# A change to a kernel

A Trainium2 kernel in Tile. Each change is traced through the code before it is run; then its result is given, and at the end why.

## The inputs

From the reference program:

~~~python
D_MODEL = 1024
BATCH = 1
SEQ = 512
DEPTH = 1
CONV_WIDTH = 512
CONV_K = 31
HGRN_HEADS = 4
HGRN_DK = 128
HGRN_DV = 128
HGRN_KW = HGRN_HEADS * HGRN_DK
HGRN_VW = HGRN_HEADS * HGRN_DV
CHUNK = 64
MEM_LEN = 256
XA_HEADS = 4
XA_HEAD_DIM = D_MODEL // XA_HEADS
N_GROUPS = 4
EXPERTS_PER_GROUP = 8
N_EXPERTS = N_GROUPS * EXPERTS_PER_GROUP
TOP_K = 2
D_FF = 512
EPS = 1e-6
ROUTER_BIAS_SCALE = 0.01
_COLS = (CONV_WIDTH, CONV_WIDTH, HGRN_KW, HGRN_KW, HGRN_VW, HGRN_VW, D_MODEL, D_MODEL)
IN_COLS = sum(_COLS)
SPLITS = [sum(_COLS[:i]) for i in range(1, len(_COLS))]
kernel_name = 'hybrid_conv_hgrn2_xattn_hmoe_layer'
_drawn_inputs = setup_inputs
def setup_inputs(seed: int = 0) -> dict:
    key = jax.random.key(seed)
    ks = iter(jax.random.split(key, 32))
    def nrm(shape, fan_in):
        return jax.random.normal(next(ks), shape, jnp.float32) * (fan_in ** -0.5)
    def gain(shape):
        return 1.0 + 0.02 * jax.random.normal(next(ks), shape, jnp.float32)
    def small(shape, scale):
        return scale * jax.random.normal(next(ks), shape, jnp.float32)
    L = DEPTH
    return {
        'x': jax.random.normal(next(ks), (BATCH, SEQ, D_MODEL), jnp.float32),
        'mem': jax.random.normal(next(ks), (BATCH, MEM_LEN, D_MODEL), jnp.float32),
        'norm_mix_g': gain((L, D_MODEL)),
        'w_in': nrm((L, D_MODEL, IN_COLS), D_MODEL),
        'conv_w': nrm((L, CONV_K, CONV_WIDTH), CONV_K),
        'conv_b': small((L, CONV_WIDTH), 0.02),
        'conv_ln_g': gain((L, CONV_WIDTH)),
        'conv_ln_b': small((L, CONV_WIDTH), 0.02),
        'conv_w_out': nrm((L, CONV_WIDTH, D_MODEL), CONV_WIDTH),
        'hgrn_lb_logits': small((L + 1, HGRN_KW), 0.5),
        'hgrn_onorm_g': gain((L, HGRN_DV)),
        'hgrn_w_out': nrm((L, HGRN_VW, D_MODEL), HGRN_VW),
        'w_mix_out': nrm((L, D_MODEL, D_MODEL), D_MODEL),
        'norm_xa_g': gain((L, D_MODEL)),
        'norm_mem_g': gain((L, D_MODEL)),
        'xa_w_q': nrm((L, D_MODEL, D_MODEL), D_MODEL),
        'xa_w_k': nrm((L, D_MODEL, D_MODEL), D_MODEL),
        'xa_w_v': nrm((L, D_MODEL, D_MODEL), D_MODEL),
        'xa_w_o': nrm((L, D_MODEL, D_MODEL), D_MODEL),
        'norm_ffn_g': gain((L, D_MODEL)),
        'router_group_w': nrm((L, D_MODEL, N_GROUPS), D_MODEL),
        'router_group_b': small((L, N_GROUPS), ROUTER_BIAS_SCALE),
        'router_expert_w': nrm((L, D_MODEL, N_EXPERTS), D_MODEL),
        'router_expert_b': small((L, N_EXPERTS), ROUTER_BIAS_SCALE),
        'moe_w_gate': nrm((L, N_EXPERTS, D_MODEL, D_FF), D_MODEL),
        'moe_w_up': nrm((L, N_EXPERTS, D_MODEL, D_FF), D_MODEL),
        'moe_w_down': nrm((L, N_EXPERTS, D_FF, D_MODEL), D_FF),
        'final_norm_g': gain((D_MODEL,)),
    }
def setup_inputs(seed=0):
    import zlib
    import numpy as np
    out = dict(_drawn_inputs(seed))
    spreads = {}
    factors = {'norm_mix_g': 3.029,
     'conv_b': 2.827,
     'conv_ln_g': 12.345,
     'conv_ln_b': 14.28,
     'hgrn_onorm_g': 5.244,
     'norm_xa_g': 8.0,
     'norm_mem_g': 4.897,
     'router_group_b': 44.264,
     'router_expert_b': 38.504,
     'final_norm_g': 9.73,
     'norm_ffn_g': 8.0}
    for name, (base, spread) in spreads.items():
        noise = np.random.default_rng([zlib.crc32(name.encode()), seed]).standard_normal(out[name].shape)
        drawn = base * np.exp(spread * noise) if base else spread * noise
        out[name] = jnp.asarray(drawn.astype(out[name].dtype))
    for name, factor in factors.items():
        out[name] = (out[name] * factor).astype(out[name].dtype)
    return out
~~~

## The kernel

This version passes the check below. Parts that the changes do not touch are left out, as marked.

~~~python
from contextlib import ExitStack
import numpy as np
import concourse.bacc as bacc
import concourse.bass as bass
import concourse.tile as tile
from concourse import bass_utils, mybir
from concourse._compat import with_exitstack
from concourse.bass import ds
F32 = mybir.dt.float32
F32R = mybir.dt.float32r
BF16 = mybir.dt.bfloat16
I32 = mybir.dt.int32
U8 = mybir.dt.uint8
AF = mybir.ActivationFunctionType
OP = mybir.AluOpType
AX = mybir.AxisListType
PSUM = bass.MemoryType.PSUM
SP, ACT, DVE = mybir.EngineType.SP, mybir.EngineType.Activation, mybir.EngineType.DVE
EPS = 1e-6
BIG = 1e30
T = 512
D = 1024
NB = 4
# ... lines 24 to 53 left out
def pe_cost(out, kw):
    n = free_size(out)
    if kw.get("lhsT") is not None and kw["lhsT"].dtype == F32R:
        return 0.42 * n if n >= 256 else 213
    return 1.68 * n if kw.get("lhsT") is not None else 110
@with_exitstack
def tile_layer(ctx, tc, x, mem, norm_mix_g, w_in, conv_w, conv_b, conv_ln_g, conv_ln_b, conv_w_out,
# ... lines 61 to 63 left out
               out, dbg=None, upto=99):
# ... lines 65 to 67 left out
    V, S, G, PE = meters
    def dump(name, ap):
        if dbg and name in dbg:
            nc.sync.dma_start(out=dbg[name], in_=ap)
# ... lines 72 to 76 left out
    const = ctx.enter_context(tc.tile_pool(name="const", bufs=1))
    keep = ctx.enter_context(tc.tile_pool(name="keep", bufs=1))
    pool = ctx.enter_context(tc.tile_pool(name="pool", bufs=3))
    psum = ctx.enter_context(tc.tile_pool(name="psum", bufs=8, space=PSUM))
    ctx.enter_context(tc.manual_schedule())
    def unit(name, dt=F32):
        return pool.tile([128, 2048], dt, name=name, tag="u", bufs=16)
    def side(name):
        return pool.tile([128, 1024], F32, name=name, tag="x", bufs=2)
    def q4(name, dt=F32, tag="o"):
        return pool.tile([128, 1024], dt, name=name, tag=tag, bufs=4 if tag == "o" else 3)
    def bank(name):
        return psum.tile([128, 512], F32, name=name, tag="b")
    plan = []
    def plan_t(w, c0, ncols, nk):
        for c in range(c0, c0 + ncols, 256):
            for k in range(0, nk, 4):
                plan.append((w, k, 4, c, 256))
    def plan_n(w, c0, ncols):
        for c in range(c0, c0 + ncols, 512):
# ... lines 97 to 99 left out
    RAW, SPL, WIDE = 4, 3, 16
    extra = []
    def push_raw():
# ... lines 103 to 115 left out
        raw = pool.tile([128, 1024], F32, name="raw", tag="raw", bufs=2)
        nc.sync.dma_start(out=raw.rearrange("p (k c) -> p k c", k=nk),
                          in_=w[k * 128:(k + nk) * 128, c:c + n].rearrange("(k p) c -> p k c", p=128))
        raws.append(raw)
    def push_split(lo_eng=None):
# ... lines 121 to 125 left out
        raw = raws[i][:, i % 2 * 1024:][:, :1024] if i < WIDE else raws[i]
        S.copy(out=hi, in_=raw)
        (lo_eng or (V if i < WIDE and i % 2 else G)).tensor_tensor(out=lo, in0=raw, in1=hi.bitcast(F32), op=OP.subtract)
# ... lines 129 to 153 left out
    def step(t):
        try:
            t[1] = next(t[0]) or 0
# ... lines 157 to 160 left out
    def drain(t=None):
        while threads if t is None else t in threads:
# ... lines 163 to 171 left out
        PE.matmul(ps, lhsT=a[0], rhs=b[0], start=start, stop=False)
        PE.matmul(ps, lhsT=a[0], rhs=b[1], start=False, stop=False)
        PE.matmul(ps, lhsT=a[1], rhs=b[0], start=False, stop=stop)
    def gemm_t(ncols, nk, act, n, evac, parts=1, mid=None):
        for c in range(0, ncols, 256):
            pss = [bank("pt") for _ in range(2)]
# ... lines 178 to 203 left out
    def gemm_n(act, blocks, evac, stagger=False, mid=None):
        pss = [bank("pn") for _ in range(blocks)]
# ... lines 206 to 227 left out
    plan_t(xa_w_k, 0, D, 8)
    plan_n(xa_w_v, 0, D)
# ... lines 230 to 236 left out
    plan_t(w_in, 6 * 512, 2 * D, 8)
    plan_t(hgrn_w_out, 0, D, 4)
    plan_t(conv_w_out, 0, D, 4)
    plan_n(w_mix_out, 0, D)
    plan_t(xa_w_q, 0, D, 8)
    plan_n(xa_w_o, 0, D)
    xs = keep.tile([128, NB, D], F32, name="xs")
# ... lines 244 to 250 left out
    extra.append(lambda: nc.sync.dma_start(out=gmix, in_=norm_mix_g.to_broadcast([128, D])))
    for b in range(NB):
        extra.append(lambda b=b: nc.sync.dma_start(out=xs[:, b, :], in_=x[b * 128:(b + 1) * 128, :]))
    extra.append(lambda: done.add("x"))
    ca = q4("ca")
    cat = [0]
    def carve(n, dt=F32):
        a = ca[:, cat[0]:cat[0] + n]
        cat[0] += n
        assert cat[0] <= 1024
        return a
    tmp = unit("tmp")
    ones = tmp[:, 0:128]
    V.memset(ones, 1.0)
    rows, trows = tmp[:, 128:256], tmp[:, 256:384]
    G.memset(tmp[:, 128:384], 0.0)
    ident = const.tile([128, 128], F32, name="ident")
    G.affine_select(ident, ones, pattern=[[1, 128]], compare_op=OP.is_equal, fill=0.0, base=0,
                    channel_multiplier=-1)
    identr = const.tile([128, 128], F32R, name="identr")
    V.tensor_copy(out=identr, in_=ident)
    onesr = const.tile([128, 128], F32R, name="onesr")
    V.tensor_copy(out=onesr, in_=ones)
    st = const.tile([128, 96], F32, name="st")
    def rsqrt(ssq, y, t, n, iters=3):
        V.tensor_scalar(ssq, ssq, 1.0 / n, EPS, op0=OP.mult, op1=OP.add)
        V.tensor_scalar(y.bitcast(I32), ssq.bitcast(I32), 1, None, op0=OP.arith_shift_right)
        V.tensor_scalar(y.bitcast(I32), y.bitcast(I32), -1.0, float(0x5F3759DF), op0=OP.mult, op1=OP.add)
        for _ in range(iters):
# ... lines 280 to 285 stand in the diff
        hv, lv = ([t.rearrange("p (k t) -> p k t", k=4) for t in s] for s in (hi, lo))
        return hv, lv
    def taker(pair):
        return lambda k: (pair[0][k // 4][:, k % 4, :], pair[1][k // 4][:, k % 4, :])
    def transposed(src, k0, dst_h, dst_l):
        ps = bank("px")
        for k in range(4):
            PE.transpose(ps[:, k * 128:(k + 1) * 128], src[:, (k0 + k) * 128:(k0 + k + 1) * 128], ident)
        pv = ps.rearrange("p (k t) -> p k t", k=4)
        S.copy(out=dst_h, in_=pv)
        V.tensor_tensor(out=dst_l, in0=pv, in1=dst_h.bitcast(F32), op=OP.subtract)
    memT = [unit("memT", F32R).rearrange("p (k t) -> p k t", k=8) for _ in range(2)]
    gmem = tmp[:, 1152:1160]
    pg = bank("pg")
    PE.transpose(pg[:, :8], grow[:8, :128], ident[:8, :8])
    V.tensor_copy(out=gmem, in_=pg[:, :8])
    sq = [q4("sq") for _ in range(2)]
    S.activation(sq[0], memx[:, 0, :], AF.Square, accum_out=st[:, 64:65])
    push_split(V)
    for k in range(8):
        pk = bank("px")[:, :256]
        for b in range(2):
            PE.transpose(pk[:, b * 128:(b + 1) * 128], memx[:, b, k * 128:(k + 1) * 128], ident)
        S.activation(memT[0][:, k, :], pk, AF.Copy, scale=gmem[:, k:k + 1])
        V.scalar_tensor_tensor(memT[1][:, k, :], pk, gmem[:, k:k + 1], memT[0][:, k, :].bitcast(F32),
                               op0=OP.mult, op1=OP.subtract)
    S.activation(sq[1], memx[:, 1, :], AF.Square, accum_out=st[:, 65:66])
    rsqrt(st[:, 64:66], st[:, 66:68], st[:, 68:70], D)
    diag, rmem = (tmp[:, c:c + 256] for c in (1280, 1536))
    for b in range(2):
        V.tensor_scalar(diag[:, b * 128:(b + 1) * 128], ident, st[:, 66 + b:67 + b], None, op0=OP.mult)
    def act_m(k):
        return memT[0][:, k, :], memT[1][:, k, :]
    vec_at, at, small = {}, 0, []
    for name, ap, n in (("cb", conv_b[0], 4), ("lng", conv_ln_g[0], 4), ("lnb", conv_ln_b[0], 4),
                        ("lb0", hgrn_lb_logits[0], 4), ("lb1", hgrn_lb_logits[1], 4), ("on", hgrn_onorm_g[0], 1),
                        ("ffn", norm_ffn_g[0], 8)):
        small.append((rows[at:at + n, :], ap.rearrange("(r p) -> r p", p=128)))
        vec_at[name] = at
        at += n
    small.append((trows[:TAPS * 4, :], conv_w.rearrange("t (c p) -> (t c) p", p=128)))
    extra.append(lambda: [nc.sync.dma_start(out=a, in_=b) for a, b in small])
    vecs = carve(32)
    taps = carve(TAPS * 4)
    def vec(name, i, n=1):
        return vecs[:, vec_at[name] + i:vec_at[name] + i + n]
    hT = act_pair("h")
    act_h = taker(hT)
    fa = carve(12)
    hv = carve(8)
    masks = carve(256).bitcast(U8).rearrange("p (l t) -> p l t", l=8)
    reset = carve(256).bitcast(BF16)
# ... lines 338 to 344 stand in the diff
    br = const.tile([128, 36], F32, name="br")
    gfn = const.tile([128, 8], F32, name="gfn")
    Mb = const.tile([128, 4, 32], BF16, name="Mb")
    ids = const.tile([1, 32], I32, name="ids")
    PCo = const.tile([128, 4, 64], F32, name="PCo")
    tli = const.tile([1, 2 * NTL + 1], I32, name="tli")
    def prepare():
        yield from until("x")
        yield 20000
        for b in range(NB):
            sq = q4("sq")
            S.activation(sq, xs[:, b, :], AF.Square, accum_out=st[:, b:b + 1])
        rsqrt(st[:, 0:4], st[:, 4:8], st[:, 8:12], D)
        yield now() + 2500
        for b in range(NB):
            t = q4("xn")
            V.scalar_tensor_tensor(t, xs[:, b, :], st[:, 4 + b:5 + b], gmix, op0=OP.mult, op1=OP.mult)
            yield now()
            for k2 in range(2):
                sl = slice(b * 128, (b + 1) * 128)
                transposed(t, k2 * 4, hT[0][k2][:, :, sl], hT[1][k2][:, :, sl])
        yield
        pv = bank("pv")
        PE.transpose(pv[:, :128], rows, ident)
        PE.transpose(pv[:, 128:256], trows, ident)
        V.tensor_copy(out=vecs, in_=pv[:, :32])
        V.tensor_copy(out=taps, in_=pv[:, 128:128 + TAPS * 4])
        lbe = tmp[:, 384:400]
        V.tensor_tensor(out=lbe[:, 8:12], in0=vec("lb0", 0, 4), in1=vec("lb1", 0, 4), op=OP.max)
        V.tensor_tensor(out=lbe[:, 0:4], in0=vec("lb0", 0, 4), in1=lbe[:, 8:12], op=OP.subtract)
        V.tensor_tensor(out=lbe[:, 4:8], in0=vec("lb1", 0, 4), in1=lbe[:, 8:12], op=OP.subtract)
        S.activation(lbe[:, 0:8], lbe[:, 0:8], AF.Exp)
        V.tensor_tensor(out=lbe[:, 12:16], in0=lbe[:, 0:4], in1=lbe[:, 4:8], op=OP.add)
        V.reciprocal(lbe[:, 12:16], lbe[:, 12:16])
        V.scalar_tensor_tensor(fa[:, 0:4], lbe[:, 4:8], 0.5, lbe[:, 12:16], op0=OP.mult, op1=OP.mult)
        V.tensor_scalar(fa[:, 4:8], fa[:, 0:4], -1.0, None, op0=OP.mult)
        V.tensor_scalar(fa[:, 8:12], fa[:, 0:4], -1.0, 1.0, op0=OP.mult, op1=OP.add)
        V.tensor_scalar(hv[:, 0:4], vec("lng", 0, 4), 0.5, None, op0=OP.mult)
        V.tensor_scalar(hv[:, 4:8], vec("lnb", 0, 4), 0.5, None, op0=OP.mult)
        yield
        prow, pcol = tmp[:, 512:640].bitcast(I32), tmp[:, 640:768].bitcast(I32)
        G.iota(prow, pattern=[[1, 128]], base=0, channel_multiplier=0)
        G.iota(pcol, pattern=[[0, 128]], base=0, channel_multiplier=1)
        xr = tmp[:, 768:896].bitcast(I32)
        V.tensor_tensor(out=xr, in0=pcol, in1=prow, op=OP.bitwise_xor)
        V.tensor_tensor(out=trib, in0=prow, in1=pcol, op=OP.is_ge)
        caus, half = tmp[:, 896:1024], tmp[:, 1024:1152]
        V.tensor_tensor(out=caus, in0=prow, in1=pcol, op=OP.is_gt)
        yield
        for li, m in enumerate(LEVELS):
            V.scalar_tensor_tensor(half, xr, float(m), caus, op0=OP.is_ge, op1=OP.mult)
            V.scalar_tensor_tensor(masks[:, li, :], xr, float(2 * m), half, op0=OP.is_lt, op1=OP.mult)
        V.tensor_copy(out=masks[:, 7, :], in_=ident)
        V.memset(reset, 1.0)
        for b in range(NB):
            V.memset(reset[:, b * 128:b * 128 + 1], 0.0)
        yield
        nc.scalar.dma_start(out=wr[:, :, 0:4], in_=router_group_w[0].rearrange("(k p) e -> p k e", p=128))
        nc.scalar.dma_start(out=wr[:, :, 4:36], in_=router_expert_w[0].rearrange("(k p) e -> p k e", p=128))
        nc.scalar.dma_start(out=br[:, 0:4], in_=router_group_b.to_broadcast([128, 4]))
        nc.scalar.dma_start(out=br[:, 4:36], in_=router_expert_b.to_broadcast([128, 32]))
# ... lines 406 to 412 stand in the diff
    keyT = unit("keyT").rearrange("p (k t) -> p k t", k=8)
    valN = unit("valN").rearrange("p (b d) -> p b d", b=2)
    start_thread(prepare())
    def ev_key(i, ps):
        if i == 0:
            pr = bank("pr")
            PE.matmul(pr[:, :256], lhsT=ones, rhs=diag, start=True, stop=True)
            V.tensor_copy(out=rmem, in_=pr[:, :256])
        V.tensor_tensor(out=keyT[:, i, :], in0=ps, in1=rmem, op=OP.mult)
    def ev_val(b, ps):
        S.activation(valN[:, b, c * 512:(c + 1) * 512], ps, AF.Copy, scale=st[:, 66 + b:67 + b])
    gemm_t(D, 8, act_m, MEM, ev_key)
    for c in range(2):
        gemm_n(act_m, 2, ev_val)
    drain()
    def u4(name, dt=F32):
        return unit(name, dt).rearrange("p (c t) -> p c t", c=4)
    Vn2 = [side("Vn").rearrange("p (b v) -> p b v", b=2) for _ in range(2)]
    Vn = [Vn2[b // 2][:, b % 2, :] for b in range(NB)]
    gemm_n(act_h, NB, lambda b, ps: S.copy(out=Vn[b], in_=ps))
    cum, kT, qT = u4("cum"), u4("kT"), u4("qT")
    def ev_f(i, ps):
        S.activation(cum[:, i, :], ps, AF.Tanh, scale=0.5)
        V.tensor_scalar(kT[:, i, :], cum[:, i, :], fa[:, 4 + i:5 + i], fa[:, i:i + 1], op0=OP.mult, op1=OP.add)
        V.tensor_scalar(cum[:, i, :], cum[:, i, :], fa[:, i:i + 1], fa[:, 8 + i:9 + i], op0=OP.mult, op1=OP.add)
    gemm_t(512, 8, act_h, T, ev_f)
# ... lines 439 to 447 left out
    def hgrn_state():
# ... lines 449 to 451 left out
        for b in range(NB):
            po = bank("po")
            for h in range(NH):
                sl = slice(h * 128, (h + 1) * 128)
# ... lines 456 to 459 left out
            if b < NB - 1:
                pk = bank("pk")
# ... lines 462 to 466 left out
                pst = bank("pst")
                for h in range(NH):
                    sl = slice(h * 128, (h + 1) * 128)
# ... lines 470 to 478 left out
        ssq, y, t = st[:, 16:32], st[:, 32:48], st[:, 48:64]
        sq = q4("sq")
        for b in range(NB):
# ... lines 482 to 485 left out
        rsqrt(ssq, y, t, 4 * 128)
        V.tensor_scalar(y, y, 0.5, None, op0=OP.mult)
        yield
        for b in range(NB):
            ov = oN[:, b, :].rearrange("p (h v) -> p h v", h=4)
            V.tensor_tensor(out=ov, in0=ov, in1=y[:, b * 4:b * 4 + 4, None].to_broadcast([128, 4, 128]), op=OP.mult)
            yield now()
        yield from until("g")
        ohl.extend((u4("oh", F32R), u4("ol", F32R)))
        for h in range(NH):
            ps = bank("pot")
            for b in range(NB):
# ... lines 498 to 500 left out
            V.scalar_tensor_tensor(ohl[1][:, h, :], gT[:, h, :], 0.5, ohl[0][:, h, :].bitcast(F32),
                                   op0=OP.mult, op1=OP.subtract)
            yield
    def hgrn_scores():
# ... lines 505 to 511 left out
        G.memset(ST, 0.0)
        def scores(li, left, right, at):
            for b in range(NB):
                yield at
                ps = bank("psc")
# ... lines 517 to 519 left out
                V.copy_predicated(ST[:, b, :].rearrange("p (h t) -> p h t", h=4),
                                  masks[:, li:li + 1, :].to_broadcast([128, 4, 128]),
                                  ps.rearrange("p (h t) -> p h t", h=4))
        prev = None
        for li, m in enumerate(LEVELS):
            z = u4("z")
            zv, cv, qv, kv = (t.rearrange("p c (n two m) -> p (c n) two m", two=2, m=m) for t in (z, cum, qT, kT))
            mid = cv[:, :, 0, m - 1:m].to_broadcast([128, 1024 // m, m])
            V.tensor_tensor(out=zv[:, :, 0, :], in0=mid, in1=cv[:, :, 0, :], op=OP.subtract)
            V.tensor_tensor(out=zv[:, :, 1, :], in0=cv[:, :, 1, :], in1=mid, op=OP.subtract)
            S.activation(z, z, AF.Exp)
            yield
            if prev is None:
                yield from until("q")
            else:
                yield from scores(li - 1, prev, prev, at)
# ... lines 536 to 540 left out
        yield from scores(7, kT, qT, 0)
        qe, ke = u4("qe"), u4("ke")
        state["qe"], state["ke"] = qe, ke
        S.activation(qe, cum, AF.Exp)
        elast = const.tile([128, 16], F32, name="elast")
# ... lines 546 to 548 left out
        V.tensor_tensor(out=kevb, in0=cvb[:, :, 127:128].to_broadcast([128, 16, 128]), in1=cvb, op=OP.subtract)
        S.activation(ke, ke, AF.Exp)
        yield from scores(6, prev, prev, at)
        V.tensor_copy(out=elast, in_=qe.rearrange("p c (n t) -> p (c n) t", t=128)[:, :, 127])
        V.tensor_tensor(out=qe, in0=qe, in1=qT, op=OP.mult)
        yield
        V.tensor_tensor(out=ke, in0=ke, in1=kT, op=OP.mult)
        yield now()
        yield from hgrn_state()
# ... lines 558 to 561 left out
    def col_sum(pair, name):
        ps = bank(name)
# ... lines 564 to 567 left out
    def conv():
        cv = u4("cv")
        for c2 in (0, 2):
            for c in (c2, c2 + 1):
                yield from until(("u", c))
# ... lines 573 to 582 left out
        dump("cv", cv)
        chl.extend((u4("ch", F32R), u4("cl", F32R)))
        def split_col(src, c):
            S.copy(out=chl[0][:, c, :], in_=src[:, c, :])
            G.tensor_tensor(out=chl[1][:, c, :], in0=src[:, c, :], in1=chl[0][:, c, :].bitcast(F32), op=OP.subtract)
# ... lines 588 to 592 left out
        S.activation(mu, pmu, AF.Copy, scale=1.0 / CW)
        yield
        sq = u4("sq")
        for c in range(4):
            V.tensor_tensor(out=cv[:, c, :], in0=cv[:, c, :], in1=mu, op=OP.subtract)
# ... lines 598 to 604 left out
        V.tensor_copy(out=v, in_=pvar)
        yield
        V.tensor_scalar(v, v, 1.0 / CW, EPS, op0=OP.mult, op1=OP.add)
        V.tensor_scalar(y.bitcast(I32), v.bitcast(I32), 1, None, op0=OP.arith_shift_right)
        V.tensor_scalar(y.bitcast(I32), y.bitcast(I32), -1.0, float(0x5F3759DF), op0=OP.mult, op1=OP.add)
        yield
        for _ in range(3):
# ... lines 612 to 622 left out
        dump("cs", cv)
# ... lines 624 to 634 left out
    if dbg:
        for n_, t_ in (("q", qT), ("u", uT), ("gsilu", gT)):
            dump(n_, t_)
# ... lines 638 to 643 left out
    gemm_t(2 * D, 8, act_h, T, ev_gate)
# ... lines 645 to 647 left out
        V.scalar_tensor_tensor(t, t, 1.0, ps, op0=OP.add, op1=OP.mult)
    gemm_t(D, 4, lambda k: (ohl[0][:, k, :], ohl[1][:, k, :]), T, ev_rec)
    drain()
    mT = act_pair("m")
    def ev_conv(i, ps):
        t0, t1 = (gates[w][i // 4][:, i % 4, :] for w in range(2))
        V.scalar_tensor_tensor(t0, t0, 1.0, ps, op0=OP.add, op1=OP.mult)
        V.tensor_tensor(out=t0, in0=t0, in1=t1, op=OP.add)
        h, l = (mT[j][i // 4][:, i % 4, :] for j in range(2))
        S.copy(out=h, in_=t0)
        G.tensor_tensor(out=l, in0=t0, in1=h.bitcast(F32), op=OP.subtract)
    gemm_t(D, 4, lambda k: (chl[0][:, k, :], chl[1][:, k, :]), T, ev_conv)
    gxa = q4("gxa")
    nc.sync.dma_start(out=gxa, in_=norm_xa_g.to_broadcast([128, D]))
    h2T = act_pair("h2")
    def resid(b, c, ps, half, col):
        t = xs[:, b, c * 512:(c + 1) * 512]
        V.scalar_tensor_tensor(t, ps, half, t, op0=OP.mult, op1=OP.add)
        sq = q4("sq")
        S.activation(sq[:, :512], t, AF.Square, accum_out=st[:, col + 4 * c + b:col + 4 * c + b + 1])
    xg = [unit("xg").rearrange("p (b d) -> p b d", b=NB) for _ in range(2)]
    def gained(b, c, eng):
        eng.tensor_tensor(out=xg[c][:, b, :], in0=xs[:, b, c * 512:(c + 1) * 512], in1=gxa[:, c * 512:(c + 1) * 512],
                          op=OP.mult)
    def h2_piece(b, c):
        sl = slice(b * 128, (b + 1) * 128)
        transposed(xg[c][:, b, :], 0, h2T[0][c][:, :, sl], h2T[1][c][:, :, sl])
    def h2_first():
        for b in range(NB):
            gained(b, 0, G)
        yield now() + 1500
        for b in range(NB):
            h2_piece(b, 0)
            yield now()
    gemm_n(taker(mT), NB, lambda b, ps: resid(b, 0, ps, 0.5, 64))
# ... lines 683 to 689 left out
    gemm_n(taker(mT), NB, ev_mix, stagger=True, mid=mid_mix)
    drain()
    dump("x1", xs)
    rq, nrq = st[:, 80:84], st[:, 84:88]
    def rest_of_h2():
        h2_piece(3, 1)
        V.tensor_tensor(out=st[:, 64:68], in0=st[:, 64:68], in1=st[:, 68:72], op=OP.add)
        rsqrt(st[:, 64:68], rq, st[:, 72:76], D)
        V.tensor_scalar(nrq, rq, -1.0 / 16.0, None, op0=OP.mult)
        V.tensor_scalar(rq, rq, 1.0 / 16.0, None, op0=OP.mult)
    mx, sm = st[:, 0:16], st[:, 16:32]
# ... lines 701 to 703 left out
    def scores(h, q2):
        Ps = unit("P").rearrange("p (b m) -> p b m", b=4)
        for b2 in range(2):
            ps = bank("psc")
# ... lines 708 to 714 left out
            V.tensor_reduce(out=mx[:, a:a + 2], in_=pv3, axis=AX.X, op=OP.max)
            V.tensor_tensor(out=mx[:, a:a + 2], in0=mx[:, a:a + 2], in1=nrq[:, b2 * 2:b2 * 2 + 2], op=OP.mult)
            for j in range(2):
                b = b2 * 2 + j
                S.activation(Ps[:, b, :256], pv3[:, j, :], AF.Exp, scale=rq[:, b:b + 1],
                             bias=mx[:, a + j:a + j + 1], accum_out=sm[:, a + j:a + j + 1])
        V.reciprocal(sm[:, h * 4:h * 4 + 4], sm[:, h * 4:h * 4 + 4])
        V.tensor_tensor(out=Ps[:, :, :256], in0=Ps[:, :, :256],
                        in1=sm[:, h * 4:h * 4 + 4, None].to_broadcast([128, 4, 256]), op=OP.mult)
        return Ps
    def probs_t(h, Ps):
        PT[h] = q4("PT").rearrange("p (c t) -> p c t", c=2)
        for mc in range(2):
            ps = bank("ppt")
            for b in range(NB):
# ... lines 730 to 734 left out
    def pv_out(h):
        for k in range(2):
            i = h * 2 + k
            ps = bank("pot")
# ... lines 739 to 742 left out
            V.tensor_tensor(out=lo, in0=ps, in1=hi.bitcast(F32), op=OP.subtract)
# ... lines 744 to 773 left out
    def segments(p):
        res, s0 = [], 0
        for j, (o, cap) in enumerate(blocks[p]):
            off = 0
            while off < cap:
                n = 32 if s0 % 64 or cap - off < 64 else 64
                res.append((s0, n, j, off))
                s0, off = s0 + n, off + n
# ... lines 782 to 794 left out
    def loader():
        for p, blk in enumerate(blocks):
            for w in range(3):
                loaded[p, w] = [[] for _ in blk]
                for i in range(2):
                    for j, (o, cap) in enumerate(blk):
                        if o >= NST and eidx[o] is None:
# ... lines 802 to 805 left out
    def load_ahead(n):
        while nload[0] < min(n, 6 * NE):
            next(loads)
            nload[0] += 1
    hn = [unit("hn").rearrange("p (b d) -> p b d", b=2) for _ in range(2)]
    hb0 = unit("hb").rearrange("p (k t) -> p k t", k=4)
    for t in (*hn, hb0):
        G.memset(t[:, 0, 0:1], 0.0)
    def hblk(b):
        return hn[b // 2][:, b % 2, :]
    for i in range(2, 10, 2):
        extra.append(lambda i=i: load_ahead(i))
    gemm_n(taker(oT), NB, lambda b, ps: resid(b, 0, ps, 1.0, 32))
    plT, pl = bank("plT"), bank("pl")
    rtmp = q4("rtmp")
    rat = [0]
    def rt(*shape):
        n = int(np.prod(shape))
        a = rtmp[:, rat[0]:rat[0] + n]
        rat[0] += n
        assert rat[0] <= 1024
        if len(shape) == 2:
            a = a.rearrange("p (a b) -> p a b", a=shape[0])
        return a
    lg = rt(4, 36)
    hb1 = {}
    def x2_t(b, half):
        ps = bank("px")
        for k in range(4):
            PE.transpose(ps[:, k * 128:(k + 1) * 128], xs[:, b, (half * 4 + k) * 128:(half * 4 + k + 1) * 128], ident)
        return ps
    def half0():
        for b in range(NB):
            ps = x2_t(b, 0)
            V.tensor_copy(out=hb0[:, :, b * 128:(b + 1) * 128], in_=ps.rearrange("p (k t) -> p k t", k=4))
            yield now()
        for k in range(4):
            PE.matmul(plT[:36, :], lhsT=wr[:, k, :], rhs=hb0[:, k, :], start=k == 0, stop=False, skip_group_check=True)
    def turned(b):
        ps = x2_t(b, 1)
        hb1[b] = q4("hb1")
        S.copy(out=hb1[b][:, 0:512], in_=ps)
    def logits(b):
        sl = slice(b * 128, (b + 1) * 128)
        for k in range(4):
            PE.matmul(plT[:36, sl], lhsT=wr[:, 4 + k, :], rhs=hb1[b][:, k * 128:(k + 1) * 128], start=False,
                      stop=k == 3, skip_group_check=True)
# ... lines 853 to 862 stand in the diff
        if eng is S:
            S.activation(h, perm, AF.Copy, scale=st[:, 36 + b:37 + b])
# ... lines 865 to 917 stand in the diff
        if b > 1:
# ... lines 919 to 968 stand in the diff
            sl = slice(k % 4 * 128, k % 4 * 128 + 128)
            for b in range(NB):
# ... lines 971 to 981 stand in the diff
    for b in range(NB):
        for j in range(2):
            PE.matmul(pcnt[j * 32:(j + 1) * 32, :1], lhsT=Mb[:, b, :], rhs=onesb[:, :1], start=b == 0, stop=b == NB - 1)
# ... lines 985 to 1002 stand in the diff
        V.tensor_copy(out=kc[:, 0:1], in_=kc[:, 6:7].bitcast(I32))
        V.tensor_scalar(krow, ppos[:, 128:160], 32.0, 32.0, op0=OP.mult, op1=OP.add)
        V.tensor_tensor(out=krow, in0=krow, in1=e_row, op=OP.subtract)
        for e in range(NST):
            V.memset(krow[:, e:e + 1], 1e6 - e)
        V.tensor_scalar(kc[:, 1:2], pcnt[:64, :1], 32.0, 32.0, op0=OP.mult, op1=OP.add)
        V.tensor_tensor(out=kc[:, 1:2], in0=kc[:, 1:2], in1=kc[:, 0:1], op=OP.subtract)
        V.tensor_scalar(kc[:, 2:3], kc[:, 0:1], float(NST), 1e6, op0=OP.is_lt, op1=OP.mult)
        V.tensor_tensor(out=kc[:, 2:3], in0=kc[:, 2:3], in1=kc[:, 0:1], op=OP.subtract)
        V.tensor_tensor(out=kc[:, 1:2], in0=kc[:, 1:2], in1=kc[:, 2:3], op=OP.max)
        V.tensor_scalar(krk[:64], krow[:64], kc[:, 1:2], 0.0, op0=OP.is_gt, op1=OP.add, accum_out=kc[:, 4:5])
        V.memset(R2, 0.0)
        for j in range(2):
            sl = slice(j * 32, (j + 1) * 32)
            V.tensor_scalar(R2[sl, sl], e_row[sl, :], kc[sl, 4:5], None, op0=OP.is_equal)
        V.tensor_copy(out=kc[:, 5:6], in_=pcnt[:64, :1])
    def ordered():
        pid = bank("pid")
        PE.matmul(pid[0:1, 0:32], lhsT=kc[0:32, 0:1], rhs=R2[0:32, 0:32], start=True, stop=True)
        PE.matmul(pid[0:1, 32:64], lhsT=kc[0:32, 5:6], rhs=R2[0:32, 0:32], start=True, stop=True)
        V.tensor_copy(out=ids, in_=pid[0:1, 0:32])
        pct = bank("pct")
        for b in range(NB):
            PE.transpose(pct[:64, b * 128:(b + 1) * 128], PC[:, b, :], ident)
        pcs = q4("pcs")
        S.copy(out=pcs[:64, :512], in_=pct[:64, :])
        ppc = bank("ppc")
        for b in range(NB):
            PE.matmul(ppc[:, b * 64:(b + 1) * 64], lhsT=pcs[:64, b * 128:(b + 1) * 128], rhs=R2, start=True, stop=True)
        V.tensor_copy(out=PCo, in_=ppc[:, :256].rearrange("p (b e) -> p b e", b=4))
        return pid
    def past_caps(pid):
# ... lines 1035 to 1040 left out
        V.tensor_tensor(out=crow, in0=pid[0:1, 32:64], in1=capr, op=OP.subtract)
        for i in range(4):
            V.tensor_scalar(nx[:, i, :], crow, float(128 * i), None, op0=OP.is_gt)
        V.tensor_tensor(out=nx[:, 0:2, :], in0=nx[:, 0:2, :], in1=nx[:, 2:4, :], op=OP.add)
        V.tensor_tensor(out=nex, in0=nx[:, 0, :], in1=nx[:, 1, :], op=OP.add)
        V.tensor_tensor_scan(endx, onesb[0:1, :32], nex, 0.0, op0=OP.mult, op1=OP.add)
        dv = t[:, 256:256 + NTL * 32].rearrange("p (j e) -> p j e", e=32)
        tf = t[:, 768:768 + 4 * NTL]
        jt, to, tb, tc_ = (tf[:, i * NTL:(i + 1) * NTL] for i in range(4))
        V.tensor_copy(out=jt, in_=e_row[0:1, :NTL])
        V.tensor_tensor(out=dv, in0=endx[:, None, :].to_broadcast([1, NTL, 32]),
                        in1=jt[:, :, None].to_broadcast([1, NTL, 32]), op=OP.is_le)
        V.tensor_reduce(out=to, in_=dv, axis=AX.X, op=OP.add)
        V.tensor_scalar(to, to, float(NE - 1), None, op0=OP.min)
        V.tensor_tensor(out=dv, in0=dv, in1=nex[:, None, :].to_broadcast([1, NTL, 32]), op=OP.mult)
        V.tensor_reduce(out=tb, in_=dv, axis=AX.X, op=OP.add)
        V.tensor_tensor(out=tb, in0=jt, in1=tb, op=OP.subtract)
        V.tensor_scalar(tb, tb, 128.0, None, op0=OP.mult)
        V.tensor_tensor(out=dv, in0=to[:, :, None].to_broadcast([1, NTL, 32]),
                        in1=e_row[0:1, None, :].to_broadcast([1, NTL, 32]), op=OP.is_equal)
        V.tensor_tensor(out=dv, in0=dv, in1=capr[:, None, :].to_broadcast([1, NTL, 32]), op=OP.mult)
        V.tensor_reduce(out=tc_, in_=dv, axis=AX.X, op=OP.add)
        V.tensor_tensor(out=tb, in0=tb, in1=tc_, op=OP.add)
        V.tensor_copy(out=tli[:, 0:2 * NTL], in_=tf[:, NTL:3 * NTL])
        V.tensor_copy(out=tli[:, 2 * NTL:], in_=endx[:, NE - 1:NE])
    acc = xs
    Y, OHT, WS = {}, {}, {}
    def turned_oh(OH):
        ps = bank("pst")
        for b in range(NB):
            PE.transpose(ps[:, b * 128:(b + 1) * 128], OH[:, b, :], ident)
        oht = q4("oht", F32R)[:, :512]
        S.copy(out=oht, in_=ps)
        return oht
    def sides(p):
        OH = OHt[p]
        OHT[p] = turned_oh(OH)
        n = len(blocks[p])
        wc = pool.tile([128, 16], F32, name="wc", tag="wc", bufs=2).rearrange("p (b j) -> p b j", b=4)
        for j, (o, cap) in enumerate(blocks[p]):
            V.tensor_copy(out=wc[:, :, j:j + 1], in_=PCo[:, :, 32 + o:33 + o])
        pw = bank("pw")
        for b in range(NB):
            PE.matmul(pw[:, 0:n], lhsT=OH[:, b, :], rhs=wc[:, b, 0:n], start=b == 0, stop=b == NB - 1)
        wsl = pool.tile([128, 8], F32, name="wsl", tag="wsl", bufs=6)
        for s0, n, j, off in segments(p):
            V.tensor_copy(out=wsl[s0:s0 + n, 0:1], in_=pw[s0:s0 + n, j:j + 1])
        WS[p] = wsl[:, 0:1]
    def proj(p, which):
        ws = loaded[p, which]
        XT = XTt[p]
        ps = bank("pg")
        for k in range(8):
            for s0, n, j, off in segments(p):
                w = ws[j][k // 4].rearrange("p (k c) -> p k c", k=4)[:, k % 4, :]
                PE.matmul(ps[s0:s0 + n, :], lhsT=XT[:, k, s0:s0 + n], rhs=w, start=k == 0, stop=k == 7)
        return ps
    def hidden(sg, hd, n=128):
        ph = bank("ph")
        for k in range(4):
            PE.transpose(ph[:, k * n:(k + 1) * n], sg[:n, k::4], ident[:n, :n])
        S.copy(out=hd[:, :4 * n], in_=ph[:, :4 * n])
    def weighted(pys, wsl, n=128):
        yh, yl = q4("yh", F32R, "wh"), q4("yl", F32R, "wl")
        for hf in range(2):
            sl = slice(hf * 512, (hf + 1) * 512)
            S.activation(yh[:n, sl], pys[hf][:n], AF.Copy, scale=wsl[:n])
            V.scalar_tensor_tensor(yl[:n, sl], pys[hf][:n], wsl[:n], yh[:n, sl].bitcast(F32),
                                   op0=OP.mult, op1=OP.subtract)
        return yh[:n], yl[:n]
    def down(p, hd):
        nw = slots(p)
        ws = loaded[p, 2]
        pys = [bank("py") for _ in range(2)]
        for k in range(4):
            for hf in range(2):
                for s0, n, j, off in segments(p):
                    w = ws[j][k // 2].rearrange("p (k c) -> p k c", k=2)[:, k % 2, hf * 512:(hf + 1) * 512]
                    PE.matmul(pys[hf][s0:s0 + n, :], lhsT=hd[:, k * nw + s0:k * nw + s0 + n], rhs=w,
                              start=k == 0, stop=k == 3)
        return weighted(pys, WS[p], nw)
    def combine(oht, y, after=None):
        for b in range(NB):
            for hf in range(2):
                ps = bank("pc")
                sl = slice(hf * 512, (hf + 1) * 512)
# ... lines 1127 to 1132 left out
    nc.scalar.dma_start(out=gfin, in_=final_norm_g[None, :].to_broadcast([128, D]))
# ... lines 1134 to 1137 left out
    def past_block(j):
# ... lines 1139 to 1142 left out
        G.iota(it6[:, :640], pattern=[[1, 640]], base=1, channel_multiplier=0, allow_small_or_imprecise_dtypes=True)
        pj = pool.tile([128, 8], F32, name="pj", tag="wsl", bufs=6)
        V.tensor_copy(out=pj[:, 0:4, None], in_=PCo[:, :, ds(oj, 1)])
        V.tensor_copy(out=pj[:, 4:8, None], in_=PCo[:, :, ds(oj + 32, 1)])
        OH = pool.tile([128, 1024], F32, name="OH", tag="raw", bufs=2)[:, :512].rearrange("p (b s) -> p b s", b=4)
        V.tensor_tensor(out=OH, in0=it6[:, ds(bj, 128)][:, None, :].to_broadcast([128, 4, 128]),
                        in1=pj[:, 0:4, None].to_broadcast([128, 4, 128]), op=OP.is_equal)
        XT = gather(OH)
        oht = turned_oh(OH)
        pw = bank("pw")
        for b in range(NB):
            PE.matmul(pw[:, :1], lhsT=OH[:, b, :], rhs=pj[:, 4 + b:5 + b], start=b == 0, stop=b == NB - 1)
        wsl = pool.tile([128, 8], F32, name="wsl", tag="wsl", bufs=6)
        V.tensor_copy(out=wsl[:, 0:1], in_=pw[:, :1])
        ws = [[load_unit(v[ds(ej, 1)].rearrange("e p c -> p (e c)"), i, "w") for i in range(2)] for v in eviews]
        def proj1(which):
            ps = bank("pg")
            for k in range(8):
                w = ws[which][k // 4].rearrange("p (k c) -> p k c", k=4)[:, k % 4, :]
                PE.matmul(ps, lhsT=XT[:, k, :], rhs=w, start=k == 0, stop=k == 7)
# ... lines 1163 to 1166 left out
        V.tensor_tensor(out=sg, in0=proj1(1), in1=sg, op=OP.mult)
        hidden(sg, hd)
        pys = []
        for hf in range(2):
            ps = bank("py")
# ... lines 1172 to 1177 left out
    for p in range(nblk):
        load_ahead(6 * sum(len(blk) for blk in blocks[:p + 1]) + 16 if p else 24)
        if p + 1 < nblk:
            one_hot(p + 1, PCo if p else PC)
# ... lines 1182 to 1188 left out
        V.tensor_tensor(out=sg[:n], in0=pu[:n], in1=sg[:n], op=OP.mult)
        if p == 0:
            pid = ordered()
        if p + 1 < nblk:
            XTt[p + 1] = gather(OHt[p + 1])
# ... lines 1194 to 1199 left out
    def last(b, hf):
        sl = slice(hf * 512, (hf + 1) * 512)
        t = q4("sq")
        S.activation(t[:, :512], acc[:, b, sl], AF.Square, accum_out=st[:, 4 * hf + b:4 * hf + b + 1])
        G.tensor_tensor(out=acc[:, b, sl], in0=acc[:, b, sl], in1=gfin[:, sl], op=OP.mult)
    combine(OHT[nblk - 1], Y[nblk - 1], last)
    V.tensor_tensor(out=st[:, 0:4], in0=st[:, 0:4], in1=st[:, 4:8], op=OP.add)
    rsqrt(st[:, 0:4], st[:, 4:8], st[:, 8:12], D)
    for b in range(NB):
        if b % 2:
            S.activation(acc[:, b, :], acc[:, b, :], AF.Copy, scale=st[:, 4 + b:5 + b])
        else:
            V.tensor_scalar(acc[:, b, :], acc[:, b, :], st[:, 4 + b:5 + b], None, op0=OP.mult)
# ... lines 1213 to 1217 left out
def kernel(**inputs):
# ... lines 1219 to 1224 left out
    o = nc.dram_tensor("out_0_dram", (1, T, D), F32, kind="ExternalOutput").ap()
# ... lines 1226 to 1229 left out
~~~

## The check

Each version is built for the chip and then run in the instruction-level simulator with its race detector on. The run must end, and the outputs must be finite and agree with the reference within bounds. A version can fail by a data race, a semaphore race, a deadlock, NaN or inf, wrong values, a read of memory that it has not written, or a refusal by the build. The simulator fills memory that was never written with NaN and refuses most reads of bytes that still belong to an earlier tile. Tile gives a tile its slot at its first write; tiles of one tag take their slots in the order in which the code first writes them, while other ready work may be reordered; a deadlock over slots is found when the kernel is built. The race detector takes semaphore waits and drains, with what follows from them, as order. Queue order serves between TensorE's matmuls and transposes, except in the row-tile case below; on another engine it does not order a compute instruction's write after an earlier compute instruction's read, whatever the distance. It also counts as data races, when nothing orders them, two engines on one PSUM bank and 32-partition quadrant, reads included; two matmuls from different row tiles of one tiling mode into one bank and quadrant; and two Pool instructions in which different Q7 cores both read or both write the same 16 partitions, the cores being counted from each operand's start partition. A wait on an engine's compute instruction covers its earlier compute instructions. Most reads of SBUF or PSUM bytes last written under another tensor's name are refused, padding included.

## Change 1, to the kernel above

~~~diff
--- before.py
+++ after.py
@@ -280,6 +280,25 @@
             V.scalar_tensor_tensor(t, y, -0.5, ssq, op0=OP.mult, op1=OP.mult)
             V.tensor_tensor(out=t, in0=t, in1=y, op=OP.mult)
             V.scalar_tensor_tensor(y, t, 1.5, y, op0=OP.add, op1=OP.mult)
+    def rsqrt_col(v, y, t, p):
+        V.tensor_scalar(y.bitcast(I32), v.bitcast(I32), 1, None, op0=OP.arith_shift_right)
+        yield
+        V.tensor_scalar(y.bitcast(I32), y.bitcast(I32), -1.0, float(0x5F3759DF), op0=OP.mult, op1=OP.add)
+        yield
+        V.scalar_tensor_tensor(t, y, v, y, op0=OP.mult, op1=OP.mult)
+        yield
+        V.tensor_scalar(t, t, -0.5, 1.5, op0=OP.mult, op1=OP.add)
+        yield
+        V.tensor_tensor(out=y, in0=y, in1=t, op=OP.mult)
+        yield
+        V.scalar_tensor_tensor(t, y, v, y, op0=OP.mult, op1=OP.mult)
+        yield
+        V.tensor_scalar(p, t, 0.375, -1.25, op0=OP.mult, op1=OP.add)
+        yield
+        V.tensor_scalar(p, p, t, 1.875, op0=OP.mult, op1=OP.add)
+        yield
+        V.tensor_tensor(out=y, in0=y, in1=p, op=OP.mult)
+        yield
     def act_pair(name, dt=F32R):
         hi = [unit(name + "h", dt) for _ in range(2)]
         lo = [unit(name + "l", dt) for _ in range(2)]
@@ -338,7 +357,7 @@
     trib = const.tile([128, 128], BF16, name="trib")
     onesb = const.tile([128, 128], BF16, name="onesb")
     it1 = const.tile([128, 128], F32, name="it1")
-    dn = const.tile([128, 32], F32, name="dn")
+    dn = const.tile([128, 4], F32, name="dn")
     e_row = const.tile([128, 32], F32, name="e_row")
     e_col = const.tile([128, 1], I32, name="e_col")
     wr = const.tile([128, 8, 36], F32, name="wr")
@@ -406,7 +425,8 @@
         nc.scalar.dma_start(out=gfn, in_=norm_ffn_g[0].rearrange("(p k) -> p k", k=8))
         V.memset(onesb, 1.0)
         G.iota(it1, pattern=[[1, 128]], base=1, channel_multiplier=0, allow_small_or_imprecise_dtypes=True)
-        G.iota(dn, pattern=[[-1, 32]], base=32, channel_multiplier=0, allow_small_or_imprecise_dtypes=True)
+        G.iota(dn, pattern=[[-1, 4]], base=4, channel_multiplier=0, allow_small_or_imprecise_dtypes=True)
+        V.tensor_scalar(dn, dn, BIG, None, op0=OP.mult)
         G.iota(e_row, pattern=[[1, 32]], base=0, channel_multiplier=0, allow_small_or_imprecise_dtypes=True)
         G.iota(e_col, pattern=[[0, 1]], base=0, channel_multiplier=1)
         V.tensor_tensor(out=wr, in0=wr, in1=vec("ffn", 0, 8)[:, :, None].to_broadcast([128, 8, 36]), op=OP.mult)
@@ -853,10 +873,11 @@
         S.copy(out=hb1[b][:36, 512:640], in_=plT[:36, sl])
     def logits_back(b):
         PE.transpose(pl[:, b * 36:(b + 1) * 36], hb1[b][:36, 512:640], ident[:36, :36])
-    def factor(b0, n):
-        s0, s1, s2 = (st[:, c + b0:c + b0 + n] for c in (32, 36, 40))
-        V.tensor_tensor(out=s0, in0=s0, in1=s1, op=OP.add)
-        rsqrt(s0, s1, s2, D)
+    def factor(b):
+        v, y, t, p = (st[:, c + b:c + b + 1] for c in (32, 36, 40, 44))
+        V.scalar_tensor_tensor(v, y, 1.0 / D, v, op0=OP.mult, op1=OP.add)
+        yield
+        yield from rsqrt_col(v, y, t, p)
     def normed(b, eng):
         perm = xs[:, b, :].rearrange("p (q k) -> p k q", k=8)
         h = hblk(b).rearrange("p (k q) -> p k q", k=8)
@@ -865,53 +886,56 @@
         else:
             eng.tensor_scalar(h, perm, st[:, 36 + b:37 + b], None, op0=OP.mult)
     gl, el = lg[:, :, 0:4], lg[:, :, 4:36]
-    tmp32, kmax = rt(4, 32), rt(4)
-    gm, gs, gsel, gex = rt(4), rt(4), rt(4, 4), rt(4, 4)
-    v0, v1, m0, m1 = rt(4), rt(4), rt(4, 32), rt(4, 32)
+    gm, gs, gsel, gex, kg = rt(4), rt(4), rt(4, 4), rt(4, 4), rt(4)
+    em, eq, rank = rt(4, 32), rt(4, 32), rt(4, 32)
+    top, quota = rt(4, 8), rt(4)
     PC = rt(4, 64)
-    def first_max(vals, n, val, sel, s):
-        nb = s.stop - s.start
-        t, v, k = tmp32[:, s, :n], val[:, s], kmax[:, s]
-        V.tensor_reduce(out=v, in_=vals, axis=AX.X, op=OP.max)
-        yield
-        V.tensor_tensor(out=t, in0=vals, in1=v[:, :, None].to_broadcast([128, nb, n]), op=OP.is_equal)
-        yield
-        V.tensor_tensor(out=t, in0=t, in1=dn[:, None, :n].to_broadcast([128, nb, n]), op=OP.mult)
-        yield
-        V.tensor_reduce(out=k, in_=t, axis=AX.X, op=OP.max)
-        yield
-        V.tensor_tensor(out=sel[:, s], in0=t, in1=k[:, :, None].to_broadcast([128, nb, n]), op=OP.is_equal)
-        yield
-    def route(b0, nb):
-        s = slice(b0, b0 + nb)
-        for b in range(b0, b0 + nb):
-            V.scalar_tensor_tensor(lg[:, b, :], pl[:, b * 36:(b + 1) * 36], st[:, 36 + b:37 + b], br,
-                                   op0=OP.mult, op1=OP.add)
-            yield
-        em = el[:, s]
-        yield from first_max(gl[:, s], 4, gm, gsel, s)
-        V.tensor_scalar(gsel[:, s], gsel[:, s], 1.0, BIG, op0=OP.subtract, op1=OP.mult)
-        yield
-        V.tensor_tensor(out=em.rearrange("p b (g e) -> p b g e", g=4), in0=em.rearrange("p b (g e) -> p b g e", g=4),
-                        in1=gsel[:, s, :, None].to_broadcast([128, nb, 4, 8]), op=OP.add)
-        yield
-        yield from first_max(em, 32, v0, m0, s)
-        V.scalar_tensor_tensor(em, m0[:, s], -4.0 * BIG, em, op0=OP.mult, op1=OP.add)
-        yield
-        yield from first_max(em, 32, v1, m1, s)
-        V.tensor_tensor(out=Mb[:, s], in0=m0[:, s], in1=m1[:, s], op=OP.add)
-    ro = route(0, 2)
-    def go_on(n):
+    def route(b):
+        def col(t):
+            return t[:, b:b + 1]
+        v0, v1 = top[:, b, 0:1], top[:, b, 1:2]
+        V.scalar_tensor_tensor(lg[:, b, :], pl[:, b * 36:(b + 1) * 36], st[:, 36 + b:37 + b], br,
+                               op0=OP.mult, op1=OP.add)
+        yield
+        V.tensor_reduce(out=col(gm), in_=gl[:, b], axis=AX.X, op=OP.max)
+        yield
+        V.scalar_tensor_tensor(gsel[:, b], gl[:, b], col(gm), dn, op0=OP.is_equal, op1=OP.mult)
+        yield
+        V.tensor_reduce(out=col(kg), in_=gsel[:, b], axis=AX.X, op=OP.max)
+        yield
+        V.scalar_tensor_tensor(em[:, b].rearrange("p (g e) -> p g e", g=4),
+                               gsel[:, b, :, None].to_broadcast([128, 4, 8]), col(kg),
+                               el[:, b].rearrange("p (g e) -> p g e", g=4), op0=OP.subtract, op1=OP.add)
+        yield
+        V.max(out=top[:, b], in_=em[:, b])
+        yield
+        V.tensor_scalar(eq[:, b], em[:, b], v1, None, op0=OP.is_equal)
+        V.tensor_scalar(col(quota), v1, v0, 1.0, op0=OP.is_equal, op1=OP.add)
+        yield
+        V.tensor_tensor_scan(rank[:, b], onesb[:, :32], eq[:, b], 0.0, op0=OP.mult, op1=OP.add)
+        yield
+        V.scalar_tensor_tensor(rank[:, b], rank[:, b], col(quota), eq[:, b], op0=OP.is_le, op1=OP.mult)
+        yield
+        V.scalar_tensor_tensor(Mb[:, b], em[:, b], v1, rank[:, b], op0=OP.is_gt, op1=OP.add)
+        yield
+    def chain(b):
+        yield from factor(b)
+        yield from route(b)
+    def go_on(gens, n=99):
         for _ in range(n):
-            next(ro, None)
+            for g in gens:
+                next(g, None)
+    ch = [chain(b) for b in range(NB)]
     def ev_o(b, ps):
+        if b == 0:
+            V.tensor_scalar(st[:, 32:36], st[:, 32:36], 1.0 / D, EPS, op0=OP.mult, op1=OP.add)
         if b == 1:
             drain()
         if b:
             logits(b - 1)
         resid(b, 1, ps, 1.0, 32)
-        if b == 2:
-            factor(0, 2)
+        if b == 1:
+            go_on(ch[0:2], 10)
     def mid_o(b):
         if b:
             turned(b - 1)
@@ -919,50 +943,41 @@
             logits_back(b - 2)
         if b == 3:
             logits_back(1)
-            go_on(6)
+            normed(0, S)
+            normed(1, G)
+            go_on(ch[0:1], 7)
     start_thread(half0())
     gemm_n(taker(oT), NB, ev_o, stagger=True, mid=mid_o)
     turned(3)
-    normed(0, S)
-    normed(1, G)
-    go_on(99)
+    go_on(ch[0:3], 4)
     logits_back(2)
     logits(3)
-    factor(2, 2)
-    logits_back(3)
-    normed(2, S)
-    normed(3, G)
-    load_ahead(14)
-    dump("x2", xs)
-    if upto < 2:
-        for b in range(NB):
-            nc.sync.dma_start(out=out[b * 128:(b + 1) * 128, :], in_=xs[:, b, :])
-        return
     ppos = bank("ppos")
     def positions(b):
         for b2 in range(b + 1):
             PE.matmul(ppos[:, b * 32:(b + 1) * 32], lhsT=trib if b2 == b else onesb, rhs=Mb[:, b2, :],
                       start=b2 == 0, stop=b2 == b)
-    positions(0)
-    positions(1)
-    for _ in route(2, 2):
-        pass
-    positions(2)
-    positions(3)
-    V.tensor_tensor(out=PC[:, :, 0:32], in0=ppos[:, :128].rearrange("p (b e) -> p b e", b=4), in1=Mb, op=OP.mult)
-    OHt, XTt = {}, {}
-    def one_hot(p, pc):
-        OH = pool.tile([128, 1024], F32, name="OH", tag="raw", bufs=2)[:, :512].rearrange("p (b s) -> p b s", b=4)
-        OHt[p] = OH
-        s0 = 0
+        V.tensor_tensor(out=PC[:, b, 0:32], in0=ppos[:, b * 32:(b + 1) * 32], in1=Mb[:, b], op=OP.mult)
+    def oh_tile():
+        return pool.tile([128, 1024], F32, name="OH", tag="raw", bufs=2)[:, :512].rearrange("p (b s) -> p b s", b=4)
+    def one_hot(p, pc, bs=slice(0, NB)):
+        OH = OHt.get(p)
+        if OH is None:
+            OH = OHt[p] = oh_tile()
+        s0, nb = 0, bs.stop - bs.start
         for o, n in blocks[p]:
-            V.tensor_tensor(out=OH[:, :, s0:s0 + n], in0=it1[:, None, :n].to_broadcast([128, 4, n]),
-                            in1=pc[:, :, o:o + 1].to_broadcast([128, 4, n]), op=OP.is_equal)
+            V.tensor_tensor(out=OH[:, bs, s0:s0 + n], in0=it1[:, None, :n].to_broadcast([128, nb, n]),
+                            in1=pc[:, bs, o:o + 1].to_broadcast([128, nb, n]), op=OP.is_equal)
             s0 += n
         if s0 < 128:
-            V.memset(OH[:, :, s0:], 0.0)
+            V.memset(OH[:, bs, s0:], 0.0)
+    def xt_rows(XT, ps, k):
+        V.tensor_tensor(out=XT[:, k:k + 4, :], in0=ps.rearrange("p (k s) -> p k s", k=4),
+                        in1=gfn[:, k:k + 4, None].to_broadcast([128, 4, 128]), op=OP.mult)
+    def xt_tile():
+        return side("XT").rearrange("p (k s) -> p k s", k=8)
     def gather(OH):
-        XT = side("XT").rearrange("p (k s) -> p k s", k=8)
+        XT = xt_tile()
         for k in range(8):
             if k % 4 == 0:
                 ps = bank("pd")
@@ -971,11 +986,39 @@
                 PE.matmul(ps[:, sl], lhsT=hblk(b)[:, k * 128:(k + 1) * 128], rhs=OH[:, b, :],
                           start=b == 0, stop=b == NB - 1)
             if k % 4 == 3:
-                V.tensor_tensor(out=XT[:, k - 3:k + 1, :], in0=ps.rearrange("p (k s) -> p k s", k=4),
-                                in1=gfn[:, k - 3:k + 1, None].to_broadcast([128, 4, 128]), op=OP.mult)
+                xt_rows(XT, ps, k - 3)
         return XT
-    one_hot(0, PC)
-    XTt[0] = gather(OHt[0])
+    OHt, XTt = {}, {}
+    g0 = [bank("pd") for _ in range(2)]
+    def gather0(b):
+        one_hot(0, PC, slice(b, b + 1))
+        for k in range(8):
+            PE.matmul(g0[k // 4][:, k % 4 * 128:k % 4 * 128 + 128], lhsT=hblk(b)[:, k * 128:(k + 1) * 128],
+                      rhs=OHt[0][:, b, :], start=b == 0 and k % 4 == 0, stop=b == NB - 1, skip_group_check=True)
+            if b == NB - 1 and k % 4 == 3:
+                xt_rows(XTt[0], g0[k // 4], k - 3)
+    positions(0)
+    gather0(0)
+    go_on(ch[1:4], 3)
+    logits_back(3)
+    go_on(ch[1:4], 4)
+    positions(1)
+    normed(2, S)
+    gather0(1)
+    go_on(ch[2:4], 5)
+    normed(3, S)
+    positions(2)
+    gather0(2)
+    go_on(ch[2:4])
+    XTt[0] = xt_tile()
+    load_ahead(14)
+    dump("x2", xs)
+    if upto < 2:
+        for b in range(NB):
+            nc.sync.dma_start(out=out[b * 128:(b + 1) * 128, :], in_=xs[:, b, :])
+        return
+    positions(3)
+    gather0(3)
     for b in range(NB):
         PE.matmul(ppos[:, 128:160], lhsT=onesb, rhs=Mb[:, b, :], start=b == 0, stop=b == NB - 1)
     pcnt = bank("pcnt")
@@ -985,18 +1028,19 @@
     kc = const.tile([64, 8], F32, name="kc")
     R2 = const.tile([64, 64], F32, name="R2")
     def weights_and_order():
+        ex, c0 = rt(4), rt(4)
         V.tensor_tensor(out=gex, in0=gl, in1=gm[:, :, None].to_broadcast([128, 4, 4]), op=OP.subtract)
+        V.tensor_tensor(out=em, in0=em, in1=top[:, :, 0:1].to_broadcast([128, 4, 32]), op=OP.subtract)
+        V.tensor_scalar(em, em, -100.0, None, op0=OP.max)
+        V.tensor_tensor(out=ex, in0=top[:, :, 1], in1=top[:, :, 0], op=OP.subtract)
         S.activation(gex, gex, AF.Exp)
-        ex, c0, c1 = rt(4), rt(4), rt(4)
-        V.tensor_tensor(out=ex, in0=v1, in1=v0, op=OP.subtract)
         S.activation(ex, ex, AF.Exp)
+        S.activation(em, em, AF.Exp)
         V.tensor_reduce(out=gs, in_=gex, axis=AX.X, op=OP.add)
         V.scalar_tensor_tensor(c0, ex, 1.0, gs, op0=OP.add, op1=OP.mult)
         V.reciprocal(c0, c0)
-        V.tensor_tensor(out=c1, in0=c0, in1=ex, op=OP.mult)
-        V.tensor_tensor(out=PC[:, :, 32:64], in0=m0, in1=c0[:, :, None].to_broadcast([128, 4, 32]), op=OP.mult)
-        V.tensor_tensor(out=tmp32, in0=m1, in1=c1[:, :, None].to_broadcast([128, 4, 32]), op=OP.mult)
-        V.tensor_tensor(out=PC[:, :, 32:64], in0=PC[:, :, 32:64], in1=tmp32, op=OP.add)
+        V.tensor_tensor(out=em, in0=em, in1=Mb, op=OP.mult)
+        V.tensor_tensor(out=PC[:, :, 32:64], in0=em, in1=c0[:, :, None].to_broadcast([128, 4, 32]), op=OP.mult)
         rw = rt(2, 32)
         krow, krk = rw[:, 0, :], rw[:, 1, :]
         V.tensor_scalar(kc[:, 6:7].bitcast(I32), e_col[:64], 31, None, op0=OP.bitwise_and)
~~~

### Trace

1. The diff hunk by hunk.
 - `rsqrt_col` is new: a generator of nine DVE instructions, each followed by a `yield`, on four one-column slices of `st`.
 - `dn` shrinks from [128,32] to [128,4]. Its iota now gives 4,3,2,1, scaled by `BIG`.
 - `factor(b)` replaces `factor(b0, n)` and uses `st` columns 32+b, 36+b, 40+b and 44+b.
 - `route(b)`, `chain(b)` and `go_on(gens, n)` replace the paired routing. Temporaries `kg, em, eq, rank, top, quota` are carved from `rtmp`. `Mb[:, b]` is now written per block.
 - `ev_o` and `mid_o` advance the chains at new points.
 - `positions(b)` now also writes `PC[:, b, 0:32]`. `one_hot` takes a block range, and `gather0(b)` accumulates in two long-lived banks `g0`.
 - The tail after the GEMM interleaves `positions`, `gather0`, `go_on`, `normed` and `logits_back`.
 - `weights_and_order` forms weights from `exp(em - v0)` times `Mb`.

2. Does `rtmp` overflow its 1024 columns? `lg` 144; `gm, gs, gsel, gex, kg` 4+4+16+16+4 = 44, giving 188; `em, eq, rank` 384, giving 572; `top` 32 and `quota` 4, giving 608; `PC` 256, giving 864; `ex, c0` 8, giving 872; `rw` 64, giving 936. The assertion `rat[0] <= 1024` holds for the printed carves.

3. Is the sum of squares right? `resid(b, 0, ps, 1.0, 32)` accumulates into column 32+b, and `resid(b, 1, ps, 1.0, 32)` into 36+b. `ev_o(0)` turns 32:36 into ssq/D + EPS once. `factor` then adds `y` times 1/D with `y` = 36+b. The sum is (s0+s1)/D + EPS. Column 36+b is then overwritten as `y`, after its read on the same engine, which Tile tracks. The last polynomial, 0.375t² − 1.25t + 1.875, with t = v·y², is 1 at t = 1 and has the right slope −0.5. It closes.

4. Does the group mask keep exact logits? For the winning group `gsel - kg` is 4e30 minus itself, or the same with a smaller multiple: exactly 0, so `el` survives. Losing groups receive about −1e30 or lower, finite in fp32. Ties fall to the first group, because `dn` descends. The chosen group holds eight experts, so `top[:, b, 0:2]` are real logits.

5. Does the tie rule select two experts? `quota` = (v1==v0)+1, `rank` is the running count of `eq`, and `rank <= quota` times `eq` keeps the first one or two. With v0 > v1, `em > v1` adds the first expert. Two are selected in both cases. The weights are 1·c0 and exp(v1−v0)·c0, with −100 clamping the masked ones. The arithmetic closes.

6. Does `g0` accumulate properly? At b=0, k=0 and k=4 carry `start=True`. By the Trainium skill's PSUM page, a start clears the written bits of the whole bank on the quadrants written, and columns whose bits are clear are overwritten by the next matmul without a start. k=1,2,3 at b=0 therefore overwrite, and b=1..3 add. k=0 is issued first among TensorE writes to that bank. Live banks are `pl`, `ppos` and two of `g0`: four of eight, the last read of `plT` being in `logits(3)`, before them in the text. This closes.

7. In `ppos`, each `positions(b)` starts a group in its own columns after the earlier group has finished. Clearing bits leaves the data alone, and the DVE read of columns b*32 onward is ordered by Tile's bank tracking. No fault here.

8. Each chain must now be counted, since consumers rely on how far it has been advanced. `factor` has one `yield` of its own and `rsqrt_col` has nine, so 10 calls complete column 36+b. `route` yields after: lg (11), gm (12), gsel (13), kg (14), em (15), max (16), eq and quota (17), scan (18), rank (19), `Mb` (20). `Mb[:, b]` is thus emitted during call 20.

9. Chain 0: `go_on(ch[0:2], 10)` gives 10, `go_on(ch[0:1], 7)` gives 17, and `go_on(ch[0:3], 4)` gives 21. `Mb[:, 0]` exists before `positions(0)`. `hblk(0)` comes from `normed(0, S)`, emitted after call 10. `pl` block 0 is written by `logits_back(b - 2)` in `mid_o`, whose guard is not printed, and `logits_back(1)` precedes chain 1's call 11.

10. Chain 1: 10, then `go_on(ch[0:3], 4)` gives 14, `go_on(ch[1:4], 3)` gives 17, `go_on(ch[1:4], 4)` gives 21. `positions(1)` follows that. It closes.

11. Chain 2: `go_on(ch[0:3], 4)` gives 4, `go_on(ch[1:4], 3)` gives 7, `go_on(ch[1:4], 4)` gives 11, `go_on(ch[2:4], 5)` gives 16. `normed(2, S)` after call 11 has its factor, and call 11 reads `pl` block 2 after `logits_back(2)`. Next in the text is `normed(3, S)`, then `positions(2)`. Is `Mb[:, 2]` written by then? Call 16 is `V.max(out=top[:, b], in_=em[:, b])`. Calls 17 to 20 have not happened; they come with `go_on(ch[2:4])`, two lines below, after `gather0(2)`.

12. `positions(2)` loops b2 = 0,1,2, and at b2 = 2 issues `PE.matmul(ppos[:, 64:96], lhsT=trib, rhs=Mb[:, 2, :], ...)`. The only printed writer of `Mb` is `V.scalar_tensor_tensor(Mb[:, b], ...)` in `route`. The tile is `const.tile([128, 4, 32], BF16, name="Mb")`, with one buffer and no printed memset. Could Tile move the later write ahead of this read? No: it derives dependencies from traced order, so the later write becomes a write after a read and must follow the matmul. Could a callback advance chain 2 elsewhere? Both calls in `ev_o` and `mid_o` slice `ch[0:2]` and `ch[0:1]`, which exclude it.

13. The consequence continues. `V.tensor_tensor(out=PC[:, 2, 0:32], ..., in1=Mb[:, 2])` reads the same unwritten bytes, and `one_hot(0, PC, slice(2, 3))` compares against the result. `positions(2)` is never repeated, so block 2's positions would also be wrong. The first event is the read itself.

14. Chain 3: 3, 7, 12 calls, so `normed(3, S)` has its factor, and call 11 onward reads `pl` block 3 after `logits_back(3)`. `go_on(ch[2:4])` then finishes it before `positions(3)`, whose own block is sound. `XTt[0] = xt_tile()` stands before `gather0(3)`, the only call that reads it.

15. Weighing: the arithmetic, the `rtmp` budget and the shared bank in `g0` all close. One fault is certain on every schedule: `positions(2)` consumes `Mb[:, 2, :]` when chain 2 has made 16 of the 20 calls needed. Those bytes have never been written, so the simulator holds NaN there. The forecast is a read of never-written memory at that matmul; a report as NaN is the less likely label for the same event.

Verdict before the run: it reads memory that it has not written, or goes out of bounds (chance of passing: 3 in 100).

### Result

The version read memory that it had not written, or went out of bounds.

~~~text
RuntimeError: Attempt to read data for sbuf tensor Mb_170 (id: 36) accessed memory that's uninitialized
~~~

## Trying a fix

Steps 11 and 12 found this fault. The message's `Mb_170` is the tile `Mb`; at `positions(2)` chain 2 has made 16 calls, while `Mb[:, 2]` needs call 20. Finishing only chain 2 before that line keeps the interleaving and leaves chain 3 its later turn.

~~~diff
--- before.py
+++ after.py
@@ -1008,4 +1008,5 @@
     go_on(ch[2:4], 5)
     normed(3, S)
+    go_on(ch[2:3])
     positions(2)
     gather0(2)
~~~

The new call runs chain 2 from 16 past call 20, so `Mb[:, 2]` is written before the matmul and before `PC` and `gather0(2)` use it. Chain 3 stays at 12 and is still finished before `positions(3)`; exhausted generators are harmless through `next(g, None)`. No tile or bank is added. What remains is a fault the early stop hid, in `g0` or the new weights. Chance of passing: 85 in 100.

The patched version passed the check.

The pass confirms that finishing chain 2 before `positions(2)` cures the read, and that none of the forecast's remaining risks failed this check; the patched version was not run on a chip. Given up is the alternation of chain 2's calls 17 to 20 with chain 3's; chain 3's early calls and the rest of the interleaving stay. The other `positions` calls already follow finished chains.

## Why change 1 failed

The deciding rule is Python's generator order, which comes from the code: an instruction is traced only when its generator reaches it, and Tile takes dependencies from traced order. Before the change `go_on(99)` ran blocks 0 and 1 to their end ahead of `positions(0)`, and `for _ in route(2, 2)` exhausted the routing of blocks 2 and 3 ahead of `positions(2)`.

A chip would be harmed (not run): the matmul would take whatever SBUF held, and `PC[:, 2, 0:32]`, the one-hot rows and the gather would follow.

The trace in hindsight. The forecast of the trace was right. Step 11 decided it, by comparing chain 2's calls with the count of step 8; step 12 then ruled out reordering and the callbacks in `ev_o` and `mid_o`. Step 9 is wrong that the guard of `logits_back(b - 2)` is not printed: the listing shows `if b > 1:` between the two hunks, so block 0 is turned back at b = 2, before chain 0's call 11. Step 14's "the only call that reads it" holds only among the `gather0` calls, since `proj` also takes `XTt[p]`, later. Neither slip touches the verdict. Step 12 relied on the only printed writer of `Mb`; the failing run shows that no unseen line had filled all the bytes read, and that the event is reported as an uninitialized read, not as NaN. The patched version's pass agrees with the steps that found the arithmetic, the `rtmp` budget and the shared banks sound.

To carry over. When a change splits work into generators advanced by counted calls, add up the calls each one has made before every consumer, and compare the sum with the call that emits the consumed tile's write.
